# Reordering of the GpSimd weight-splitting waits (high and low parts in a 16-slot ring) and relocation of the final output stores from the SP queue to the ScalarE queue

A Trainium2 kernel in raw Bass, reviewed for correctness before it was run.

## The reference

~~~python
import math
import jax, jax.numpy as jnp
from jax import lax
import numpy as np
D_MODEL = 1024
BATCH = 1
SEQ = 1024
DEPTH = 1
PLE_DIM = 256
D_RNN = 1280
RNN_BLOCKS = 10
RNN_BLOCK_W = D_RNN // RNN_BLOCKS
CONV_W = 4
LRU_C = 8.0
HEAD_DIM = 128
HEADS_PER_GROUP = 4
ATTN_PATTERNS = ((128, 1), (512, 4), (2048, 16))
N_GROUPS = len(ATTN_PATTERNS)
ATT_W = HEADS_PER_GROUP * HEAD_DIM
QKV_W = N_GROUPS * 3 * ATT_W
N_BRANCH = 2
N_IN = 2 * D_RNN + QKV_W + ATT_W + N_BRANCH * D_MODEL
ROPE_THETA = 10000.0
EPS = 1e-6
OFF_Z_RNN = D_RNN
OFF_QKV = 2 * D_RNN
OFF_Z_ATT = OFF_QKV + QKV_W
OFF_GATES = OFF_Z_ATT + ATT_W
kernel_name = "hybrid_rglru_dilated_attn_block"
def rms_norm(x, gain):
    xf = x.astype(jnp.float32)
    var = jnp.mean(xf * xf, axis=-1, keepdims=True)
    return (xf * lax.rsqrt(var + EPS) * gain.astype(jnp.float32)).astype(x.dtype)
def rope(t, cos, sin):
    t1, t2 = jnp.split(t.astype(jnp.float32), 2, axis=-1)
    c = cos[None, :, None, None, :]
    s = sin[None, :, None, None, :]
    return jnp.concatenate([t1 * c - t2 * s, t2 * c + t1 * s], axis=-1).astype(t.dtype)
def causal_depthwise_conv(x, w, b):
    s = x.shape[1]
    xp = jnp.pad(x, ((0, 0), (CONV_W - 1, 0), (0, 0)))
    y = b[None, None, :]
    for k in range(CONV_W):
        y = y + w[k][None, None, :] * xp[:, k:k + s]
    return y
def rg_lru(x, w_a, b_a, w_x, b_x, lam):
    b, s, _ = x.shape
    xf = x.astype(jnp.float32)
    xb = xf.reshape(b, s, RNN_BLOCKS, RNN_BLOCK_W)
    r = jax.nn.sigmoid(jnp.einsum('bsni,nij->bsnj', xb, w_a.astype(jnp.float32)).reshape(b, s, D_RNN) + b_a.astype(jnp.float32))
    i = jax.nn.sigmoid(jnp.einsum('bsni,nij->bsnj', xb, w_x.astype(jnp.float32)).reshape(b, s, D_RNN) + b_x.astype(jnp.float32))
    log_a = -LRU_C * r * jax.nn.softplus(-lam.astype(jnp.float32))[None, None, :]
    a = jnp.exp(log_a)
    mult = jnp.sqrt(-jnp.expm1(2.0 * log_a))
    mult = mult.at[:, 0].set(1.0)
    u = mult * (i * xf)
    def combine(left, right):
        a_l, u_l = left
        a_r, u_r = right
        return a_l * a_r, a_r * u_l + u_r
    _, h = lax.associative_scan(combine, (a, u), axis=1)
    return h.astype(x.dtype)
def dilated_window_attention(q, k, v, window, dilation):
    b, s, h, hd = q.shape
    blk = window // dilation
    sub_len = s // dilation
    n_blk = -(-sub_len // blk)
    padded = n_blk * blk
    def sub(t):
        return t.reshape(b, sub_len, dilation, h, hd)
    qb = jnp.pad(sub(q), ((0, 0), (0, padded - sub_len), (0, 0), (0, 0), (0, 0)))
    qb = qb.reshape(b, n_blk, blk, dilation, h, hd)
    def key_blocks(t):
        tp = jnp.pad(sub(t), ((0, 0), (blk, padded - sub_len), (0, 0), (0, 0), (0, 0)))
        prev = tp[:, :padded].reshape(b, n_blk, blk, dilation, h, hd)
        cur = tp[:, blk:].reshape(b, n_blk, blk, dilation, h, hd)
        return jnp.concatenate([prev, cur], axis=2)
    kb = key_blocks(k)
    vb = key_blocks(v)
    scores = jnp.einsum('bnqchd,bnkchd->bnchqk', qb, kb,
                        preferred_element_type=jnp.float32) * (hd ** -0.5)
    qi = jnp.arange(blk)[:, None]
    kj = jnp.arange(2 * blk)[None, :]
    dist = qi + blk - kj
    key_pos = jnp.arange(n_blk)[:, None, None] * blk + kj[None] - blk
    valid = ((dist >= 0) & (dist <= blk))[None] & (key_pos >= 0)
    scores = jnp.where(valid[None, :, None, None], scores, -jnp.inf)
    m = jnp.max(scores, axis=-1, keepdims=True)
    e = jnp.exp(scores - m)
    den = jnp.sum(e, axis=-1)
    o = jnp.einsum('bnchqk,bnkchd->bnqchd', e, vb.astype(jnp.float32))
    o = o / jnp.moveaxis(den, -1, 2)[..., None]
    lse = jnp.moveaxis(m[..., 0] + jnp.log(den), -1, 2)
    o = o.reshape(b, padded, dilation, h, hd)[:, :sub_len].reshape(b, s, h, hd)
    lse = lse.reshape(b, padded, dilation, h)[:, :sub_len].reshape(b, s, h)
    return o, lse
def setup_inputs(seed: int = 0) -> dict:
    key = jax.random.key(seed)
    ks = jax.random.split(key, 24)
    f32 = jnp.float32
    def nrm(k, shape, scale):
        return jax.random.normal(k, shape, f32) * scale
    u = jax.random.uniform(ks[9], (DEPTH, D_RNN), f32, minval=0.9, maxval=0.999)
    return {
        "x": nrm(ks[0], (BATCH, SEQ, D_MODEL), 1.0),
        "p": nrm(ks[1], (DEPTH, BATCH, SEQ, PLE_DIM), 1.0),
        "norm_mix": 1.0 + nrm(ks[2], (DEPTH, D_MODEL), 0.02),
        "w_in": nrm(ks[3], (DEPTH, D_MODEL, N_IN), D_MODEL ** -0.5),
        "b_in": nrm(ks[4], (DEPTH, N_IN), 0.01),
        "conv_w": nrm(ks[5], (DEPTH, CONV_W, D_RNN), CONV_W ** -0.5),
        "conv_b": nrm(ks[6], (DEPTH, D_RNN), 0.01),
        "w_rg_a": nrm(ks[7], (DEPTH, RNN_BLOCKS, RNN_BLOCK_W, RNN_BLOCK_W), RNN_BLOCK_W ** -0.5),
        "b_rg_a": nrm(ks[8], (DEPTH, D_RNN), 0.01),
        "w_rg_x": nrm(ks[10], (DEPTH, RNN_BLOCKS, RNN_BLOCK_W, RNN_BLOCK_W), RNN_BLOCK_W ** -0.5),
        "b_rg_x": nrm(ks[11], (DEPTH, D_RNN), 0.01),
        "lru_lambda": jnp.log(u) - jnp.log1p(-u),
        "q_norm": 1.0 + nrm(ks[12], (DEPTH, N_GROUPS, HEAD_DIM), 0.02),
        "k_norm": 1.0 + nrm(ks[13], (DEPTH, N_GROUPS, HEAD_DIM), 0.02),
        "w_o_rnn": nrm(ks[14], (DEPTH, D_RNN, D_MODEL), D_RNN ** -0.5),
        "w_o_att": nrm(ks[15], (DEPTH, ATT_W, D_MODEL), ATT_W ** -0.5),
        "w_out": nrm(ks[16], (DEPTH, D_MODEL, D_MODEL), D_MODEL ** -0.5),
        "norm_ple": 1.0 + nrm(ks[17], (DEPTH, D_MODEL), 0.02),
        "w_ple_gate": nrm(ks[18], (DEPTH, D_MODEL, D_MODEL), D_MODEL ** -0.5),
        "b_ple_gate": nrm(ks[19], (DEPTH, D_MODEL), 0.01),
        "w_ple": nrm(ks[20], (DEPTH, PLE_DIM, D_MODEL), PLE_DIM ** -0.5),
    }
def reference(x, p, norm_mix, w_in, b_in, conv_w, conv_b, w_rg_a, b_rg_a, w_rg_x, b_rg_x,
              lru_lambda, q_norm, k_norm, w_o_rnn, w_o_att, w_out, norm_ple, w_ple_gate,
              b_ple_gate, w_ple):
    b, s, _ = x.shape
    pos = jnp.arange(s, dtype=jnp.float32)
    inv_freq = ROPE_THETA ** (-jnp.arange(0, HEAD_DIM, 2, dtype=jnp.float32) / HEAD_DIM)
    ang = pos[:, None] * inv_freq[None, :]
    cos, sin = jnp.cos(ang), jnp.sin(ang)
    for layer in range(DEPTH):
        hn = rms_norm(x, norm_mix[layer])
        proj = jnp.einsum('bsd,dn->bsn', hn, w_in[layer]) + b_in[layer]
        x_rnn = proj[..., :OFF_Z_RNN]
        z_rnn = proj[..., OFF_Z_RNN:OFF_QKV]
        qkv = proj[..., OFF_QKV:OFF_Z_ATT]
        z_att = proj[..., OFF_Z_ATT:OFF_GATES]
        gates = jax.nn.sigmoid(proj[..., OFF_GATES:].reshape(b, s, N_BRANCH, D_MODEL))
        xc = causal_depthwise_conv(x_rnn, conv_w[layer], conv_b[layer])
        h_rnn = rg_lru(xc, w_rg_a[layer], b_rg_a[layer], w_rg_x[layer], b_rg_x[layer], lru_lambda[layer])
        y_rnn = h_rnn * jax.nn.silu(z_rnn)
        qkv = qkv.reshape(b, s, N_GROUPS, 3, HEADS_PER_GROUP, HEAD_DIM)
        q = rms_norm(qkv[:, :, :, 0], q_norm[layer][:, None, :])
        k = rms_norm(qkv[:, :, :, 1], k_norm[layer][:, None, :])
        v = qkv[:, :, :, 2]
        q = rope(q, cos, sin)
        k = rope(k, cos, sin)
        outs, lses = [], []
        for g, (window, dilation) in enumerate(ATTN_PATTERNS):
            o_g, lse_g = dilated_window_attention(q[:, :, g], k[:, :, g], v[:, :, g], window, dilation)
            outs.append(o_g)
            lses.append(lse_g)
        wts = jax.nn.softmax(jnp.stack(lses, axis=0), axis=0)
        att = jnp.sum(wts[..., None] * jnp.stack(outs, axis=0), axis=0)
        att = att.astype(x.dtype).reshape(b, s, ATT_W)
        y_att = att * jax.nn.silu(z_att)
        yr = jnp.einsum('bsc,cd->bsd', y_rnn, w_o_rnn[layer])
        ya = jnp.einsum('bsc,cd->bsd', y_att, w_o_att[layer])
        merged = gates[:, :, 0] * yr + gates[:, :, 1] * ya
        x = x + jnp.einsum('bsd,de->bse', merged, w_out[layer])
        pe = jnp.einsum('bsk,kd->bsd', p[layer], w_ple[layer])
        pg = jax.nn.sigmoid(jnp.einsum('bsd,de->bse', rms_norm(x, norm_ple[layer]), w_ple_gate[layer]) + b_ple_gate[layer])
        x = x + pg * pe
    return x
_drawn_inputs = setup_inputs
def setup_inputs(seed=0):
    import zlib
    import numpy as np
    out = dict(_drawn_inputs(seed))
    spreads = {}
    factors = {'norm_mix': 8.0,
     'b_in': 8.0,
     'conv_b': 24.238,
     'b_rg_a': 64.0,
     'b_rg_x': 64.0,
     'q_norm': 8.0,
     'k_norm': 8.0,
     'norm_ple': 64.0,
     'b_ple_gate': 64.0,
     'p': 3.089,
     'w_ple_gate': 4.625,
     'w_ple': 3.092}
    for name, (base, spread) in spreads.items():
        noise = np.random.default_rng([zlib.crc32(name.encode()), seed]).standard_normal(out[name].shape)
        drawn = base * np.exp(spread * noise) if base else spread * noise
        out[name] = __import__('jax').numpy.asarray(drawn.astype(out[name].dtype))
    for name, factor in factors.items():
        out[name] = (out[name] * factor).astype(out[name].dtype)
    return out
~~~

## The kernel before

This version passed the check below.

Parts that the change does not touch are left out, as marked.

~~~python
from contextlib import ExitStack
import numpy as np
import concourse.bass as bass
from concourse import mybir
F32 = mybir.dt.float32
F32R = mybir.dt.float32r
ALU = mybir.AluOpType
ACT = mybir.ActivationFunctionType
P = 128
S = 1024
D = 1024
HALF = 512
NT = S // P
KD = D // P
RNN = 1280
NJ = RNN // P
CONV = 4
LRU_C = 8.0
HEADS = 4
GROUPS = 3
PLE = 256
KP = PLE // P
HD = 128
UNITS = GROUPS * HEADS
QKV = 3 * HD
EPS = 1e-6
SCALE = float(HD) ** -0.5
MASKED = -1.0e30
CLASSES = (1, 4, 8)
OFF_Z_RNN = RNN
OFF_QKV = 2 * RNN
OFF_Z_ATT = OFF_QKV + GROUPS * 3 * HEADS * HD
OFF_GATES = OFF_Z_ATT + HEADS * HD
PIECES_RNN = NJ * 2 * KD // 4
PIECES_QKV = UNITS * KD
PIECES_TAIL = (HEADS * KD + 2 * KD * KD + KD * HEADS + KD * NJ) // 4 + 2 * KD + 2 * (KD + KP)
RAW = 4
RING = 16
FIRST_QKV = PIECES_RNN
FIRST_TAIL = FIRST_QKV + PIECES_QKV
PIECES = FIRST_TAIL + PIECES_TAIL
Z_MAIN = [("gate", t, h) for t in range(12) for h in range(2)] \
    + [("z", t, h) for t in range(4) for h in range(2)] \
    + [("gate", t, h) for t in range(12, 16) for h in range(2)]
SLOTS_A = UNITS * NT
LAG_T, LAG_QK, LAG_ET, LAG_PV = 9, 11, 12, 13
N_A = 4 * NJ
N_Z = N_A + SLOTS_A
N_O = N_Z + len(Z_MAIN)
N_W = N_O + 3 * 2 * KD
N_P = N_W + 2 * NT
def has_prev(g, tile):
    return (g == 0 and tile > 0) or (g == 1 and tile % 2 == 1)
def group_rows(stat, w, g, hd):
    first = (w * SLOTS_A + (g * HEADS + hd) * NT) * P
    classes = CLASSES[g]
    return bass.AP(stat.tensor, first, [[P // classes, NT], [NT * P // classes, classes], [1, P // classes]])
def build_layer(nc, a):
    stack = ExitStack()
    with stack:
        def sem(name):
            return stack.enter_context(nc.semaphore(name))
        base = (nc.sbuf_base + 31) // 32 * 32
        def at(name, shape, dt, off):
            return nc.alloc_sbuf_tensor_at(name, shape, dt, offset=base + off)
        H, R, RW = 0, 65536, 131072
        C = RW + RAW * HALF * 4
# ... lines 68 to 77 left out
        X = C + 1440
        hn_hi = at("hn_hi", [P, KD, S], F32R, H)
        hn_lo = at("hn_lo", [P, KD, S], F32R, H + 32768)
        w_hi = at("w_hi", [P, RING, HALF], F32R, R)
        w_lo = at("w_lo", [P, RING, HALF], F32R, R + 32768)
        raw = at("raw", [P, RAW, HALF], F32, RW)
        x_nat = at("x_nat", [P, NT, D], F32, X)
        x_junk = at("x_junk", [P, D], F32, X + 32768)
# ... lines 86 to 96 left out
        w_rg = at("w_rg", [P, 2 * NJ, P], F32, X + 57376)
        qkv = at("qkv", [P, 2, NT, QKV], F32, X)
        qkT = at("qkT", [P, 2, S], F32, X + 24576)
        cossin = at("cossin", [P, 2, NT, 2, HD // 2], F32, X + 32768)
# ... lines 101 to 115 left out
        rstd_qk = at("rstd_qk", [P, NT, 2], F32, X + 67392)
        bias_qkv = at("bias_qkv", [P, 2, QKV], F32, X + 67616)
        g_out = at("g_out", [P, 2, HALF], F32, X + 67616)
        o_in = at("o_in", [P, 2, S], F32, X)
# ... lines 120 to 130 left out
        NA = 5
# ... lines 132 to 145 left out
        bias_ple = at("bias_ple", [P, D], F32, H + 40960)
        fin = at("fin", [P, 3, HALF], F32, X + 65536)
        bank = [stack.enter_context(nc.psum_tensor(f"bank{i}", [P, HALF], F32)) for i in range(8)]
        y_dram = nc.dram_tensor("y_dram", (NJ, 2, P, S), F32, kind="Internal").ap()
        o_dram = nc.dram_tensor("o_dram", (UNITS, P, S), F32, kind="Internal").ap()
        gate_dram = nc.dram_tensor("gate_dram", (2 * KD, P, S), F32, kind="Internal").ap()
        stat_dram = nc.dram_tensor("stat_dram", (2, SLOTS_A, P), F32, kind="Internal").ap()
        mw_dram = nc.dram_tensor("mw_dram", (GROUPS, HEADS * NT, P), F32, kind="Internal").ap()
        raw_in = [sem(f"raw_in{i}") for i in range(RAW)]
        hi_cut = sem("hi_cut")
        w_ready = sem("w_ready")
        w_used = sem("w_used")
        consts_in = sem("consts_in")
        wrg_in = sem("wrg_in")
# ... lines 160 to 233 left out
        xg_done = sem("xg_done")
        xgT_done = sem("xgT_done")
        xgT_hi_done = sem("xgT_hi_done")
        xgT_lo_done = sem("xgT_lo_done")
        pre_done = sem("pre_done")
        pg_done = sem("pg_done")
        pe_mul = sem("pe_mul")
        fin_done = sem("fin_done")
        fin_out = [sem(f"fin_out{i}") for i in range(3)]
        def evacuated(n):
            if n < N_A:
                j, r = divmod(n, 4)
                return (x_evac, 2 * j + r + 1) if r < 2 else (sz_done, 2 * j + r - 1)
            if n < N_Z:
                return qkv_done, n - N_A + 1
            if n < N_O:
                q = n - N_Z
                kind = Z_MAIN[q][0]
                done = sum(1 for m in Z_MAIN[:q + 1] if m[0] == kind)
                return (gate_done if kind == "gate" else za_done), done
            if n < N_W:
                return o_evac, n - N_O + 1
            if n < N_P:
                return x2_done, n - N_W + 1
            i, b = divmod(n - N_P, 2)
            return (pe_mul if b else pre_done), i + 1
        block = stack.enter_context(nc.Block())
        @block.sync
        def _(sp):
            def load(s, src, width):
                sp.dma_start(raw[:, s, 0:width], src).then_inc(raw_in[s], 16)
            for s in range(RAW):
                load(s, a["w_rnn_s"][s], HALF)
            with sp.Fori(1, PIECES_RNN // RAW) as i:
                for s in range(RAW):
                    sp.wait_ge(w_ready, RAW * i + (s + 1 - RAW))
                    load(s, a["w_rnn_s"][RAW * i + s], HALF)
            with sp.Fori(0, PIECES_QKV // RAW) as i:
                for s in range(RAW):
                    sp.wait_ge(w_ready, RAW * i + (FIRST_QKV + s + 1 - RAW))
                    load(s, a["w_qkv_s"][RAW * i + s], QKV)
            with sp.Fori(0, PIECES_TAIL // RAW) as i:
                for s in range(RAW):
                    sp.wait_ge(w_ready, RAW * i + (FIRST_TAIL + s + 1 - RAW))
                    load(s, a["w_tail_s"][RAW * i + s], HALF)
            for i in range(2 * NT):
                eh, t = divmod(i, NT)
                sp.wait_ge(fin_done, i + 1)
                sp.dma_start(a["out"][t * P:(t + 1) * P, eh * HALF:(eh + 1) * HALF],
                             fin[:, i % 3]).then_inc(fin_out[i % 3], 16)
            for r in range(3):
                sp.wait_ge(fin_out[r], 16 * len(range(r, 2 * NT, 3)))
        @block.gpsimd
        def _(pool):
            nc.gpsimd.memset(eps_t[:], EPS).then_inc(consts_set, 1)
            def cut(s, r, width, landed, piece, free):
                pool.wait_ge(raw_in[s], landed)
                if free is not None:
                    pool.wait_ge(w_used, free)
                nc.gpsimd.tensor_scalar(w_hi[:, r, 0:width], raw[:, s, 0:width], 1.0, 1.0,
                                        ALU.mult, ALU.mult).then_inc(hi_cut, 1)
                pool.wait_ge(hi_cut, piece + 1)
                nc.gpsimd.tensor_tensor(w_lo[:, r, 0:width], raw[:, s, 0:width],
                                        w_hi[:, r, 0:width].bitcast(F32), ALU.subtract).then_inc(w_ready, 1)
            def cut_ring(first, count, width):
                turns = count // RING if first >= RING else 0
                if turns > 1:
                    with pool.Fori(0, turns) as i:
                        for c in range(RING):
                            p = first + c
                            cut(p % RAW, p % RING, width, i * (16 * RING // RAW) + 16 * (p // RAW + 1),
                                i * RING + p, i * RING + (p - RING + 1))
                else:
                    turns = 0
                for p in range(first + turns * RING, first + count):
                    cut(p % RAW, p % RING, width, 16 * (p // RAW + 1), p,
                        p - RING + 1 if p >= RING else None)
            cut_ring(0, RING, HALF)
            cut_ring(RING, PIECES_RNN - RING, HALF)
            cut_ring(FIRST_QKV, PIECES_QKV, QKV)
            cut_ring(FIRST_TAIL, PIECES_TAIL, HALF)
        @block.scalar
        def _(act):
            steps = [0]
            def act_link(ins):
                steps[0] += 1
                ins.then_inc(act_step, 1)
                act.wait_ge(act_step, steps[0])
            for t in range(4):
                act.dma_start(x_nat[:, t], a["x"][t * P:(t + 1) * P, :]).then_inc(x_in[t], 16)
            for dst, src in ((ident, "ident"), (bias_in, "bias_in"), (chan, "chan"), (gain_mix, "gain_mix")):
                act.dma_start(dst[:], a[src]).then_inc(consts_in, 16)
            for t in range(4, NT):
                act.dma_start(x_nat[:, t], a["x"][t * P:(t + 1) * P, :]).then_inc(x_in[t], 16)
            act.dma_start(w_rg[:], a["w_rg"]).then_inc(wrg_in, 16)
            for u in range(2):
                act.dma_start(bias_qkv[:, u], a["bias_qkv"][u:u + 1, :].to_broadcast([P, QKV])).then_inc(bq_in[u], 16)
            act.wait_ge(consts_set, 1)
            for t in range(NT):
                act.wait_ge(x_in[t], 16)
                act_link(nc.scalar.activation(x_junk[:], x_nat[:, t], ACT.Square, accum_out=ssq_x[:, t:t + 1]))
                nc.scalar.activation(std_x[:, t:t + 1], ssq_x[:, t:t + 1], ACT.Sqrt, bias=eps_t[:],
                                     scale=1.0 / D).then_inc(x_std, 1)
            act.wait_ge(consts_in, 64)
            act_link(nc.scalar.activation(sp_t[:, 0], chan[:, 7], ACT.Abs))
            nc.scalar.activation(sp_t[:, 1], sp_t[:, 0], ACT.Exp, scale=-1.0).then_inc(lam_exp, 1)
            for n in range(2 * KD):
                h, k = divmod(n, KD)
                act.wait_ge(xT_done, n + 1)
                nc.scalar.activation(hn_hi[:, k, h * HALF:(h + 1) * HALF], bank[n % 8][:], ACT.Copy,
                                     scale=gain_mix[:, k:k + 1]).then_inc(hn_hi_done, 1)
            def spill_y(j):
                act.wait_ge(y_cut, j + 1)
                act.dma_start(y_dram[j, 0], y_hi[:].bitcast(F32)).then_inc(y_out, 16)
                act.dma_start(y_dram[j, 1], y_lo[:].bitcast(F32)).then_inc(y_out, 16)
            for j in range(NJ + 1):
                if j >= 1:
                    i = j - 1
                    if i >= 2:
                        act.wait_ge(y_done, i - 1)
                    for h in range(2):
                        act.wait_ge(proj_done, 4 * i + 3 + h)
                        nc.scalar.activation(sgbuf[:, i % 2, h * HALF:(h + 1) * HALF], bank[2 + h][:], ACT.Sigmoid,
                                             bias=bias_in[:, NJ + i:NJ + i + 1]).then_inc(z_sig, 1)
                if j < NJ:
                    if j == 0:
# ... lines 360 to 366 left out
                if j >= 1:
# ... lines 368 to 372 left out
                    for h in range(2):
                        hs = slice(h * HALF, (h + 1) * HALF)
                        nc.scalar.activation(rbuf[:, hs], bank[4 + h][:], ACT.Sigmoid,
                                             bias=chan[:, 5, i:i + 1]).then_inc(r_done, 1)
                        nc.scalar.activation(ibuf[:, i % 2, hs], bank[6 + h][:], ACT.Sigmoid,
                                             bias=chan[:, 6, i:i + 1]).then_inc(rg_read, 1)
                    act.wait_ge(r_done, 2 * i + 2)
# ... lines 380 to 391 left out
            for g in range(2):
                act.dma_start(cossin[:, g], a["cossin"][g]).then_inc(cs_in[g], 16)
            for G in range(SLOTS_A + len(Z_MAIN)):
                if G < SLOTS_A:
                    u, s = divmod(G, NT)
                    act.wait_ge(qkv_done, G + 1)
                    if G >= 1:
# ... lines 399 to 403 left out
                    if s == NT - 1:
# ... lines 405 to 409 left out
                        if u + 2 < UNITS:
                            act.dma_start(bias_qkv[:, u % 2], a["bias_qkv"][u + 2:u + 3, :].to_broadcast([P, QKV])
                                          ).then_inc(bq_in[u % 2], 16)
                if G == 6 * NT:
# ... lines 414 to 416 left out
                if 0 <= g < SLOTS_A:
                    act.wait_ge(tq_done, g + 1)
                    if g >= NT:
                        act.wait_ge(qk_done, g - NT + 2 if g % NT < NT - 1 else g - NT + 1)
                    s = g % NT
                    nc.scalar.activation(qkT[:, :, s * P:(s + 1) * P],
# ... lines 423 to 425 left out
                if 0 <= g < SLOTS_A:
                    grp, tile = g // (HEADS * NT), g % NT
                    c0 = 0 if has_prev(grp, tile) else P
                    act.wait_ge(max_done, g + 1)
                    if g >= 2:
# ... lines 431 to 434 left out
                if 0 <= g < SLOTS_A:
                    u, s = divmod(g, NT)
                    act.wait_ge(pv_done, g + 1)
                    if u >= 2 and s == 0:
# ... lines 439 to 474 left out
                for i in loads:
                    hd, g = divmod(i, GROUPS)
                    if i >= 2:
                        act.wait_ge(ow_used, i - 1)
# ... lines 479 to 482 left out
                if 0 <= q:
# ... lines 484 to 486 left out
                    if kind == "gate":
# ... lines 488 to 490 left out
                        if i >= 2:
                            act.wait_ge(gate_out[i % 2], 16 * (i // 2))
                        nc.scalar.activation(g_out[:, i % 2], bank[n % 4][:], ACT.Sigmoid,
                                             bias=bias_in[:, OFF_GATES // P + t:OFF_GATES // P + t + 1]
                                             ).then_inc(gate_done, 1)
                        act.wait_ge(gate_done, i + 1)
                        act.dma_start(gate_dram[t, :, h * HALF:(h + 1) * HALF], g_out[:, i % 2]
                                      ).then_inc(gate_out[i % 2], 16)
                    else:
                        if t >= 2 and h == 0:
                            act.wait_ge(ya_done, t - 1)
                        nc.scalar.activation(z_buf[:, t % 2, h * HALF:(h + 1) * HALF], bank[n % 4][:], ACT.Sigmoid,
                                             bias=bias_in[:, OFF_Z_ATT // P + t:OFF_Z_ATT // P + t + 1]
                                             ).then_inc(za_sig, 1)
# ... lines 505 to 512 left out
            def load_gate(i):
                stage, r = divmod(i, 2 * KD)
                d, h = divmod(r, 2)
                if i >= 3:
                    act.wait_ge(*((o_evac, i - 2) if i - 3 < n_stage else (m_sum, i - 2 - n_stage)))
                act.dma_start(g_in[:, i % 3], gate_dram[(KD if stage == 0 else 0) + d, :, h * HALF:(h + 1) * HALF]
                              ).then_inc(g_in_s[i % 3], 16)
            act.wait_ge(ya_done, HEADS)
            for i in range(3 * n_stage):
# ... lines 522 to 531 left out
                if i == 2 * n_stage:
                    act.wait_ge(proj_done, N_O + 2 * n_stage)
                    for t in (4, 5):
                        act.dma_start(x2[t][:], a["x"][t * P:(t + 1) * P, :]).then_inc(x2_in[t], 16)
                if i + 2 < 3 * n_stage:
                    load_gate(i + 2)
                if i >= 2 * n_stage:
                    d, h = divmod(i - 2 * n_stage, 2)
                    act.wait_ge(o_evac, i + 1)
                    act.wait_ge(vec_sum, i - 2 * n_stage + 1)
                    nc.scalar.activation(m_hi[:, d, h * HALF:(h + 1) * HALF], g_in[:, i % 3],
                                         ACT.Copy).then_inc(m_hi_done, 1)
            act.wait_ge(proj_done, N_W)
            act.dma_start(p_nat[:], a["p"].rearrange("(t p) k -> p t k", p=P)).then_inc(pcon_in, 16)
            for t in (6, 7):
                act.dma_start(x2[t][:], a["x"][t * P:(t + 1) * P, :]).then_inc(x2_in[t], 16)
            act.dma_start(gain_ple[:], a["gain_ple"].to_broadcast([P, D])).then_inc(pcon_in, 16)
            for t in range(NT):
                act.wait_ge(pT_done, t + 1)
                nc.scalar.activation(pT_hi[:, :, t * P:(t + 1) * P],
                                     bank[4 + t % 2][:, 0:KP * P].rearrange("p (k q) -> p k q", k=KP),
                                     ACT.Copy).then_inc(pT_hi_done, 1)
            act.dma_start(bias_ple[:], a["bias_ple"].to_broadcast([P, D])).then_inc(bple_in, 16)
            def xgT_hi(t):
                act.wait_ge(xgT_done, t + 1)
                for b in range(2):
                    nc.scalar.activation(m_hi[:, 4 * b:4 * b + 4, t * P:(t + 1) * P],
                                         bank[4 + b][:].rearrange("p (k q) -> p k q", k=4),
                                         ACT.Copy).then_inc(xgT_hi_done, 1)
            for t in range(NT):
                act.wait_ge(x2_done, NT + t + 1)
                if t == 0:
                    act.wait_ge(pT_lo_done, NT)
                act_link(nc.scalar.activation(bank[6][:], x2[t][:, 0:HALF], ACT.Square,
                                              accum_out=ssq_x[:, t:t + 1]))
                act_link(nc.scalar.activation(bank[7][:], x2[t][:, HALF:D], ACT.Square,
                                              accum_out=rstd_x[:, t:t + 1]))
                act_link(nc.scalar.activation(ssq_x[:, t:t + 1], ssq_x[:, t:t + 1], ACT.Identity,
                                              bias=rstd_x[:, t:t + 1]))
                nc.scalar.activation(std_x[:, t:t + 1], ssq_x[:, t:t + 1], ACT.Sqrt, bias=eps_t[:],
                                     scale=1.0 / D).then_inc(x2_std, 1)
                if t >= 2:
                    xgT_hi(t - 2)
            for t in (NT - 2, NT - 1):
                xgT_hi(t)
            for i in range(2 * NT):
                act.wait_ge(pre_done, i + 1)
                nc.scalar.activation(fin[:, i % 3], fin[:, i % 3], ACT.Sigmoid).then_inc(pg_done, 1)
        @block.vector
        def _(dve):
            steps = [0]
            def link(ins):
                steps[0] += 1
                ins.then_inc(vec_step, 1)
                dve.wait_ge(vec_step, steps[0])
            V = nc.vector
            for t in range(NT):
                dve.wait_ge(x_std, t + 1)
                link(V.reciprocal(rstd_x[:, t:t + 1], std_x[:, t:t + 1]))
                V.tensor_scalar(x_nat[:, t], x_nat[:, t], rstd_x[:, t:t + 1], None, ALU.mult).then_inc(x_scaled, 1)
            dve.wait_ge(lam_exp, 1)
            e, q, z, z2, sr, mx = (sp_t[:, i] for i in (1, 2, 3, 4, 5, 0))
            link(V.tensor_scalar(q, e, 2.0, None, ALU.add))
            link(V.reciprocal(z2, q))
            link(V.tensor_tensor(z, e, z2, ALU.mult))
            link(V.tensor_tensor(z2, z, z, ALU.mult))
            link(V.tensor_scalar(sr, z2, 1.0 / 15, 1.0 / 13, ALU.mult, ALU.add))
            for odd in (11, 9, 7, 5, 3, 1):
                link(V.tensor_tensor(q, sr, z2, ALU.mult))
                link(V.tensor_scalar(sr, q, 1.0 / odd, None, ALU.add))
            link(V.tensor_tensor(q, sr, z, ALU.mult))
            link(V.tensor_scalar(mx, chan[:, 7], -1.0, 0.0, ALU.mult, ALU.max))
            link(V.scalar_tensor_tensor(sr, q, 2.0, mx, ALU.mult, ALU.add))
            V.tensor_scalar(c_pos[:], sr, LRU_C, None, ALU.mult)
            V.tensor_scalar(c_neg[:], sr, -LRU_C, None, ALU.mult).then_inc(c_done, 1)
            for n in range(2 * KD):
                h, k = divmod(n, KD)
                hs = slice(h * HALF, (h + 1) * HALF)
                dve.wait_ge(hn_hi_done, n + 1)
                V.scalar_tensor_tensor(hn_lo[:, k, hs], bank[n % 8][:], gain_mix[:, k:k + 1],
                                       hn_hi[:, k, hs].bitcast(F32), ALU.mult, ALU.subtract).then_inc(hn_lo_done, 1)
            for b in range(2):
                link(V.memset(x_pad[:, b, 0:CONV - 1], 0.0))
            for j in range(NJ + 1):
                if j >= 1:
                    i = j - 1
                    for h in range(2):
                        dve.wait_ge(z_sig, 2 * i + 1 + h)
                        hs = slice(h * HALF, (h + 1) * HALF)
                        V.scalar_tensor_tensor(sgbuf[:, i % 2, hs], bank[2 + h][:], bias_in[:, NJ + i:NJ + i + 1],
                                               sgbuf[:, i % 2, hs], ALU.add, ALU.mult).then_inc(sz_done, 1)
                if j < NJ:
                    b = j % 2
# ... lines 625 to 629 left out
                    for k in (2, 1, 0):
                        ins = V.scalar_tensor_tensor(xc[:, b], x_pad[:, b, k:k + S], chan[:, k, j:j + 1], xc[:, b],
                                                     ALU.mult, ALU.add)
                        if k:
                            link(ins)
                        else:
                            ins.then_inc(xc_ready, 1)
                if j >= 1:
# ... lines 638 to 653 left out
                    link(V.tensor_copy(y_hi[:], ibuf[:, b]))
                    V.tensor_tensor(y_lo[:], ibuf[:, b], y_hi[:].bitcast(F32), ALU.subtract).then_inc(y_cut, 1)
            dve.wait_ge(y_out, 32 * NJ)
            dve.wait_ge(y_cut, NJ)
            def merge_step(i):
                hd, g = divmod(i, GROUPS)
                dve.wait_ge(ow_in[i % 2], 32 * (i // 2 + 1))
                w = wt_in[:, i % 2]
                o = o_in[:, i % 2]
                if g == 0:
                    V.tensor_tensor(att[:], o, w, ALU.mult).then_inc(ow_used, 1)
                    dve.wait_ge(ow_used, i + 1)
                else:
                    if g == 1:
                        o4 = o.rearrange("p (c n i) -> p c n i", c=4, n=2)
# ... lines 669 to 672 left out
                        for n in range(2):
                            ins = V.tensor_tensor(a4[:, :, n], a4[:, :, n], o4[:, :, n], ALU.add)
                    else:
                        o4 = o.rearrange("p (c i) -> p c i", c=8)
                        w4 = w.rearrange("p (i c) -> p c i", c=8)
# ... lines 678 to 682 left out
            dve.wait_ge(acon_in, 32)
            for G in range(SLOTS_A + len(Z_MAIN)):
                if G < SLOTS_A:
                    u, s = divmod(G, NT)
                    if s == 0:
                        dve.wait_ge(bq_in[u % 2], 16 * (u // 2 + 1))
                    dve.wait_ge(proj_done, N_A + G + 1)
                    if G >= 2 * NT:
                        dve.wait_ge(pv_done, min(G - 2 * NT + 2, SLOTS_A))
                    V.tensor_tensor(qkv[:, u % 2, s], bank[(N_A + G) % 4][:, 0:QKV], bias_qkv[:, u % 2],
                                    ALU.add).then_inc(qkv_done, 1)
                g = G - NT
                if 0 <= g < SLOTS_A:
                    u, s = divmod(g, NT)
                    grp = u // HEADS
                    if s == 0:
# ... lines 699 to 716 left out
                    link(V.tensor_tensor(qks[:, :, 1], qkn[:, :, 0], sn3, ALU.mult))
                    V.tensor_tensor(rot[:, :, 0], rot[:, :, 0], qks[:, :, 0], ALU.subtract)
                    V.tensor_tensor(rot[:, :, 1], rot[:, :, 1], qks[:, :, 1], ALU.add).then_inc(qkr_done, 1)
                g = G - LAG_QK
                if 0 <= g < SLOTS_A:
                    grp, tile = g // (HEADS * NT), g % NT
                    c0 = 0 if has_prev(grp, tile) else P
                    dve.wait_ge(qk_done, g + 1)
                    if g >= 2:
                        dve.wait_ge(exp_done, g - 1)
                    link(V.tensor_tensor_reduce(out=scores[:, g % 2, c0:], in0=bank[5][:, c0:2 * P],
                                                in1=masks[:, grp, c0:], scale=SCALE, scalar=-3.0e38,
                                                op0=ALU.add, op1=ALU.max, accum_out=row_max[:, g:g + 1]))
                    V.tensor_scalar(neg_max[:, g:g + 1], row_max[:, g:g + 1], -1.0, None,
                                    ALU.mult).then_inc(max_done, 1)
                g = G - LAG_ET
                if 0 <= g < SLOTS_A:
                    grp, tile = g // (HEADS * NT), g % NT
                    c0 = 0 if has_prev(grp, tile) else P
                    dve.wait_ge(et_done, g + 1)
                    if g >= 2:
# ... lines 738 to 743 left out
                if q == 18:
# ... lines 745 to 747 left out
                    def nat(t, g):
                        return t if g == 0 else t.rearrange("p (i c) -> p i c", c=CLASSES[g])
                    neg = [v[:, 0] for v in view]
                    dn = [v[:, 1] for v in view]
# ... lines 752 to 754 left out
                    for g in range(GROUPS):
                        ins = V.tensor_tensor(nat(merge_d[:, g], g), nat(merge_m[:], g), neg[g], ALU.subtract)
                    ins.then_inc(mdiff_done, 1)
                    dve.wait_ge(mexp_done, 1)
# ... lines 759 to 766 left out
                if q >= 0 and Z_MAIN[q][0] == "z":
# ... lines 768 to 777 left out
                    if h == 1:
# ... lines 779 to 781 left out
                        V.tensor_tensor(ya_lo[:, t], z_buf[:, t % 2], ya_hi[:, t].bitcast(F32),
                                        ALU.subtract).then_inc(ya_done, 1)
            n_stage = 2 * KD
            for i in range(3 * n_stage):
                stage, r = divmod(i, n_stage)
                d, h = divmod(r, 2)
                hs = slice(h * HALF, (h + 1) * HALF)
                n = N_O + i
# ... lines 790 to 792 left out
                if stage == 0:
                    V.tensor_tensor(msum[:, d, hs], bank[n % 4][:], gt, ALU.mult).then_inc(o_evac, 1)
                else:
                    V.tensor_tensor(gt, bank[n % 4][:], gt, ALU.mult).then_inc(o_evac, 1)
                    dve.wait_ge(o_evac, i + 1)
                    if stage == 1:
                        V.tensor_tensor(msum[:, d, hs], msum[:, d, hs], gt, ALU.add).then_inc(m_sum, 1)
                    else:
                        V.tensor_tensor(gt, msum[:, d, hs], gt, ALU.add).then_inc(vec_sum, 1)
                        dve.wait_ge(m_hi_done, i - 2 * n_stage + 1)
                        V.tensor_tensor(m_lo[:, d, hs], gt, m_hi[:, d, hs].bitcast(F32),
                                        ALU.subtract).then_inc(m_sum, 1)
            def xgT_lo(t):
                dve.wait_ge(xgT_hi_done, 2 * t + 2)
                for b in range(2):
                    V.tensor_tensor(m_lo[:, 4 * b:4 * b + 4, t * P:(t + 1) * P],
                                    bank[4 + b][:].rearrange("p (k q) -> p k q", k=4),
                                    m_hi[:, 4 * b:4 * b + 4, t * P:(t + 1) * P].bitcast(F32),
                                    ALU.subtract).then_inc(xgT_lo_done, 1)
            for i in range(2 * NT):
                eh, t = divmod(i, NT)
                n = N_W + i
                if eh == 0:
                    dve.wait_ge(x2_in[t], 16)
                dve.wait_ge(proj_done, n + 1)
                hs = slice(eh * HALF, (eh + 1) * HALF)
                V.tensor_tensor(x2[t][:, hs], bank[n % 4][:], x2[t][:, hs], ALU.add).then_inc(x2_done, 1)
                if eh == 0:
                    dve.wait_ge(pT_hi_done, t + 1)
                    V.tensor_tensor(pT_lo[:, :, t * P:(t + 1) * P],
                                    bank[4 + t % 2][:, 0:KP * P].rearrange("p (k q) -> p k q", k=KP),
                                    pT_hi[:, :, t * P:(t + 1) * P].bitcast(F32), ALU.subtract).then_inc(pT_lo_done, 1)
                else:
                    dve.wait_ge(x2_std, t + 1)
                    link(V.reciprocal(rstd_x[:, t:t + 1], std_x[:, t:t + 1]))
# ... lines 828 to 836 left out
            for i in range(2 * NT + 1):
                if i < 2 * NT:
                    eh, t = divmod(i, NT)
                    hs = slice(eh * HALF, (eh + 1) * HALF)
                    n = N_P + 2 * i
                    dve.wait_ge(proj_done, n + 1)
                    if i >= 3:
                        dve.wait_ge(fin_out[i % 3], 16 * (i // 3))
                    V.tensor_tensor(fin[:, i % 3], bank[n % 4][:], bias_ple[:, hs], ALU.add).then_inc(pre_done, 1)
                if i >= 1:
                    m = i - 1
                    eh, t = divmod(m, NT)
                    hs = slice(eh * HALF, (eh + 1) * HALF)
                    n = N_P + 2 * m + 1
                    dve.wait_ge(pg_done, m + 1)
                    dve.wait_ge(proj_done, n + 1)
                    V.tensor_tensor(fin[:, m % 3], bank[n % 4][:], fin[:, m % 3], ALU.mult).then_inc(pe_mul, 1)
                    dve.wait_ge(pe_mul, m + 1)
                    V.tensor_tensor(fin[:, m % 3], fin[:, m % 3], x2[t][:, hs], ALU.add).then_inc(fin_done, 1)
        @block.tensor
        def _(pe):
            T = nc.tensor
            seen = [0]
            def need(p):
                if p + 1 > seen[0]:
                    pe.wait_ge(w_ready, p + 1)
                    seen[0] = p + 1
            used = [0]
            def passes(out, lhs, rhs, first, last):
                ins = T.matmul(out, lhs[0], rhs[0], start=first, stop=False)
                if used[0]:
                    ins.then_inc(w_used, used[0])
                    used[0] = 0
                T.matmul(out, lhs[0], rhs[1], start=False, stop=False)
                return T.matmul(out, lhs[1], rhs[0], start=False, stop=last)
            def transposed(n, first_block, blocks, rhs_of, last_half):
                out = bank[n % 4]
                for b in range(blocks):
                    gb = first_block + b
                    p, c = divmod(gb, 4)
                    need(p)
                    cs = slice(c * P, (c + 1) * P)
                    ins = passes(out[:], (w_hi[:, p % RING, cs], w_lo[:, p % RING, cs]), rhs_of(b),
                                 b == 0, b == blocks - 1)
                    if b == blocks - 1:
                        ins.then_inc(proj_done, 1)
                        used[0] = int(last_half and c == 3)
                    elif last_half and c == 3:
                        ins.then_inc(w_used, 1)
            def hn_half(h):
                hs = slice(h * HALF, (h + 1) * HALF)
                return lambda k: (hn_hi[:, k, hs], hn_lo[:, k, hs])
            pe.wait_ge(consts_in, 64)
            for n in range(2 * KD):
                h, k = divmod(n, KD)
                pe.wait_ge(x_scaled, 4 * h + 4)
                if n >= 8:
# ... lines 894 to 920 left out
            def attention(G):
# ... lines 922 to 933 left out
                if 0 <= g < SLOTS_A:
# ... lines 935 to 937 left out
                    if g >= 1:
                        pe.wait_ge(max_done, g)
                    k0 = (tile - 1 if prev else tile) * P
                    T.matmul(bank[5][:, 0 if prev else P:2 * P], qkT[:, 0, tile * P:(tile + 1) * P],
                             qkT[:, 1, k0:(tile + 1) * P], start=True, stop=True).then_inc(qk_done, 1)
                g = G - LAG_ET
                if 0 <= g < SLOTS_A:
                    grp, tile = g // (HEADS * NT), g % NT
                    pe.wait_ge(exp_done, g + 1)
                    if g >= 1:
                        pe.wait_ge(etc_done, g)
                    for b in ((0, 1) if has_prev(grp, tile) else (1,)):
                        ins = T.transpose(bank[6][:, b * P:(b + 1) * P], probs[:, g % 2, b * P:(b + 1) * P], ident[:])
                    ins.then_inc(et_done, 1)
                g = G - LAG_PV
                if 0 <= g < SLOTS_A:
# ... lines 954 to 956 left out
                    if g >= 1:
                        pe.wait_ge(ot_done, g)
                    parts = (0, 1) if has_prev(grp, tile) else (1,)
                    for b in parts:
                        ins = T.matmul(bank[7][:, 0:P], qkv[:, u % 2, tile - 1 + b, 2 * HD:QKV],
# ... lines 962 to 970 left out
            for G in range(SLOTS_A):
# ... lines 972 to 976 left out
                for k in range(KD):
# ... lines 978 to 984 left out
                    elif s == NT - 1:
                        ins.then_inc(w_used, 1)
                if G == 0:
                    gate_products(NJ - 1)
# ... lines 989 to 1022 left out
            def natural(n, lhs, p0, rows_k, last_tile):
                for k in range(rows_k):
# ... lines 1025 to 1031 left out
                    elif last_tile:
                        ins.then_inc(w_used, 1)
            def xg_transposes(t):
                pe.wait_ge(xg_done, t + 1)
# ... lines 1036 to 1100 left out
def kernel(**inputs):
# ... lines 1102 to 1149 left out
    aps = {k[3:]: nc.dram_tensor(k, v.shape, mybir.dt.from_np(v.dtype), kind="ExternalInput").ap()
           for k, v in arrays.items()}
    aps["out"] = nc.dram_tensor("out", (S, D), F32, kind="ExternalOutput").ap()
# ... lines 1153 to 1156 left out
~~~

## The change

The weight cutter on GpSimd now does the low part of piece `p - 1` and the high part of piece `p` back to back, with the landing and slot-free waits of piece `p` taken before both. This leaves no wait between the two instructions, and the wait on `hi_cut` has a longer gap to hide in. The three phases share one `cut(p, turn)` with a per-piece width, and a single trailing `lo_part` finishes the last piece. The final stores are issued from ScalarE one step behind the sigmoid, so SP is left with only the weight stream.

~~~diff
--- before.py
+++ after.py
@@ -275,44 +275,41 @@
             with sp.Fori(0, PIECES_TAIL // RAW) as i:
                 for s in range(RAW):
                     sp.wait_ge(w_ready, RAW * i + (FIRST_TAIL + s + 1 - RAW))
                     load(s, a["w_tail_s"][RAW * i + s], HALF)
-            for i in range(2 * NT):
-                eh, t = divmod(i, NT)
-                sp.wait_ge(fin_done, i + 1)
-                sp.dma_start(a["out"][t * P:(t + 1) * P, eh * HALF:(eh + 1) * HALF],
-                             fin[:, i % 3]).then_inc(fin_out[i % 3], 16)
-            for r in range(3):
-                sp.wait_ge(fin_out[r], 16 * len(range(r, 2 * NT, 3)))
         @block.gpsimd
         def _(pool):
             nc.gpsimd.memset(eps_t[:], EPS).then_inc(consts_set, 1)
-            def cut(s, r, width, landed, piece, free):
-                pool.wait_ge(raw_in[s], landed)
-                if free is not None:
-                    pool.wait_ge(w_used, free)
-                nc.gpsimd.tensor_scalar(w_hi[:, r, 0:width], raw[:, s, 0:width], 1.0, 1.0,
+            def lo_part(p, width, done):
+                pool.wait_ge(hi_cut, done)
+                nc.gpsimd.tensor_tensor(w_lo[:, p % RING, 0:width], raw[:, p % RAW, 0:width],
+                                        w_hi[:, p % RING, 0:width].bitcast(F32), ALU.subtract).then_inc(w_ready, 1)
+            def hi_part(p, width):
+                nc.gpsimd.tensor_scalar(w_hi[:, p % RING, 0:width], raw[:, p % RAW, 0:width], 1.0, 1.0,
                                         ALU.mult, ALU.mult).then_inc(hi_cut, 1)
-                pool.wait_ge(hi_cut, piece + 1)
-                nc.gpsimd.tensor_tensor(w_lo[:, r, 0:width], raw[:, s, 0:width],
-                                        w_hi[:, r, 0:width].bitcast(F32), ALU.subtract).then_inc(w_ready, 1)
-            def cut_ring(first, count, width):
-                turns = count // RING if first >= RING else 0
+            def width_of(p):
+                return QKV if FIRST_QKV <= p < FIRST_TAIL else HALF
+            def cut(p, turn=0):
+                pool.wait_ge(raw_in[p % RAW], turn * (16 * RING // RAW) + 16 * (p // RAW + 1))
+                if p >= RING:
+                    pool.wait_ge(w_used, turn * RING + (p - RING + 1))
+                if p >= 1:
+                    lo_part(p - 1, width_of(p - 1), turn * RING + p)
+                hi_part(p, width_of(p))
+            for first, count in ((0, PIECES_RNN), (FIRST_QKV, PIECES_QKV), (FIRST_TAIL, PIECES_TAIL)):
+                alone = RING if first == 0 else 1
+                turns = (count - alone) // RING
+                for p in range(first, first + alone):
+                    cut(p)
                 if turns > 1:
-                    with pool.Fori(0, turns) as i:
+                    with pool.Fori(0, turns) as turn:
                         for c in range(RING):
-                            p = first + c
-                            cut(p % RAW, p % RING, width, i * (16 * RING // RAW) + 16 * (p // RAW + 1),
-                                i * RING + p, i * RING + (p - RING + 1))
+                            cut(first + alone + c, turn)
                 else:
                     turns = 0
-                for p in range(first + turns * RING, first + count):
-                    cut(p % RAW, p % RING, width, 16 * (p // RAW + 1), p,
-                        p - RING + 1 if p >= RING else None)
-            cut_ring(0, RING, HALF)
-            cut_ring(RING, PIECES_RNN - RING, HALF)
-            cut_ring(FIRST_QKV, PIECES_QKV, QKV)
-            cut_ring(FIRST_TAIL, PIECES_TAIL, HALF)
+                for p in range(first + alone + turns * RING, first + count):
+                    cut(p)
+            lo_part(PIECES - 1, HALF, PIECES)
         @block.scalar
         def _(act):
             steps = [0]
             def act_link(ins):
@@ -573,11 +570,19 @@
                 if t >= 2:
                     xgT_hi(t - 2)
             for t in (NT - 2, NT - 1):
                 xgT_hi(t)
-            for i in range(2 * NT):
-                act.wait_ge(pre_done, i + 1)
-                nc.scalar.activation(fin[:, i % 3], fin[:, i % 3], ACT.Sigmoid).then_inc(pg_done, 1)
+            for i in range(2 * NT + 1):
+                if i < 2 * NT:
+                    act.wait_ge(pre_done, i + 1)
+                    nc.scalar.activation(fin[:, i % 3], fin[:, i % 3], ACT.Sigmoid).then_inc(pg_done, 1)
+                if i >= 1:
+                    eh, t = divmod(i - 1, NT)
+                    act.wait_ge(fin_done, i)
+                    act.dma_start(a["out"][t * P:(t + 1) * P, eh * HALF:(eh + 1) * HALF],
+                                  fin[:, (i - 1) % 3]).then_inc(fin_out[(i - 1) % 3], 16)
+            for r in range(3):
+                act.wait_ge(fin_out[r], 16 * len(range(r, 2 * NT, 3)))
         @block.vector
         def _(dve):
             steps = [0]
             def link(ins):
~~~

## The check

The check is the build for the chip, then a run in the instruction-level simulator with its race detector on. The run must end, and the outputs must be finite and agree with the reference within bounds. The ways it can end:

A. it passes
B. a data race: two accesses to the same memory (SBUF, PSUM or DRAM) that nothing orders, a PSUM bank conflict among them
C. a semaphore race: a wait that different increments can meet, or an increment or clear that is not ordered with a wait and can change what the wait sees
D. deadlock or hang: instructions wait on each other for ever, whether the build finds the cycle, the simulator stops, or the run times out
E. NaN or inf turns up in an output or on the way
F. wrong values: finite, but they differ from the reference by more than the check allows
G. a read of memory that was never written or still holds another tile's data, or an access out of bounds
H. the build refuses the kernel: no space, an operand or instruction that the hardware rules do not allow, or a check of the builder such as low-precision accumulation
I. the chip stops the program with an error

## The review, before the run

**Instruction order on GpSimd.** The old stream was hi0, lo0, hi1, lo1 and so on. The new one runs `cut(0)` = hi0, `cut(1)` = lo0, hi1, `cut(2)` = lo1, hi2, with `lo_part(PIECES - 1, HALF, PIECES)` at the end. The order of writes is the same. Only the `raw_in` and `w_used` waits of piece p move ahead of lo(p-1). No ordering edge is lost, so the main new risk is a cycle.

**Cycle through SP.** The load of piece p waits for `w_ready` >= p-3. When `cut(p)` waits on `raw_in`, lo parts through p-2 have been issued, so `w_ready` reaches p-1. There is no cycle, including at 40 and 136, where the SP loops change source.

**Cycle through PE (least trusted place).** lo(p-1) now needs `w_used` >= p-15, so a PE that needs piece q must already have released q-14 pieces.
- QKV holds 8 pieces per unit. At unit u the released count is 40+8u, less one deferred through `used[0]`, and the highest need is 40+8u+7, so the gap is 8.
- Each `w_out` half holds 8 pieces. Each PLE half holds `KD + KP` = 10, so the gap is about 10.
- The transposed stages hold a few pieces each.
- At the end, `cut(239)` waits for 224 releases. Piece 223 is freed by the last tile of the first PLE half, which needs nothing above 229. lo(229) waits for 215 releases, the last of them from `w_out`.

All gaps are below 14. Some of the PE code is elided, so a wider window there is the residual doubt.

**Counts in `cut`.** `PIECES_RNN` = 40, `PIECES_QKV` = 96, `PIECES_TAIL` = 104, total 240.
- RNN: alone 16, 24//16 = 1 turn, so it is unrolled.
- QKV: alone 1, 95//16 = 5 turns, pieces 41..120, then 121..135 unrolled.
- Tail: alone 1, 103//16 = 6 turns, pieces 137..232, then 233..239 unrolled.

Each turn adds 16 pieces, which is +64 on a `raw_in` slot, +16 on `w_used` and +16 on `hi_cut`. The code has these as `turn * (16 * RING // RAW)` and `turn * RING`. Slots `p % RAW` and `p % RING` do not change with the turn. The wait `turn * RING + p` means hi(p-1) is complete.

**Widths.** `cut(40)` does lo(39) at 512 and hi(40) at 384, and `cut(136)` does the reverse. One piece peeled off each later phase keeps `width_of(p - 1)` constant inside the loops. No unwritten columns of `raw` or `w_hi` are read.

**Reuse of `raw`, `w_hi`, `w_lo`.** SP overwrites a raw slot after `w_ready`, which lo(p) raises after waiting for hi(p), so both readers are done. hi(p) still follows `w_used` >= p-15, and lo(p) comes later still. lo(p-1) and hi(p) may overlap on the Q7 cores, but they touch different raw and ring slots. PE sees `w_ready` >= p+1 only when both parts are written.

**Output stores.** ScalarE step i runs sigmoid i, then waits `fin_done` >= i and stores item i-1. DVE reaches `fin_done` = i once `pg_done` = i, which comes from ScalarE step i-1, so there is no cycle. DVE's bias add for item i waits on `fin_out[i % 3]` >= 16*(i//3). That store is item i-3, issued at ScalarE step i-2, before the `pre_done` wait of step i. `fin_out[r]` has one store in flight at a time. The sigmoid slot i%3 differs from the store slot (i-1)%3. The final waits are 96, 80 and 80, matching 6, 5 and 5 stores, and ScalarE now holds them.

**SP.** It ends after its last load, and GpSimd's `raw_in` waits cover every load.

**Build.** ScalarE already issues DMAs, and the loop expressions have the same form as before. The `p >= 1` and `p >= RING` tests act on Python integers.

**Numerics.** Operations and operands are unchanged, and so are the PSUM accesses.

Chances: A 94%, B 1%, C 1%, D 2%, E 0.3%, F 0.7%, G 0.3%, H 0.5%, I 0.2%.

Forecast: A.

## The result

The version passed the check.

## An earlier try

An earlier version of this change deadlocked:

~~~text
DeadlockException: Deadlock detected!
simulate(): machine quiescent with 30 timeline(s) still parked — deadlock:
  core 0 I-13672: parked on DeviceAcquire { device: Engine { engine: PE, component: WAIT_STAGE }, role: OTHER, parts: DeviceParts { mask: 65535, mode: 0 } }
  core 0 I-13672: parked on SemWait { wait: SyncWait { sync_type: semaphore, id: 210, ant_name: Some("pe_mul"), wait_mode: sem_ge_imm, wait_value: Some(3), wait_reg: None }, receive_overhead_ns: 29 }
  core 0 I-13673: parked on DeviceAcquire { device: Engine { engine: PE, component: WAIT_STAGE }, role: OTHER, parts: DeviceParts { mask: 65535, mode: 0 } }
  core 0 I-13674: parked on DeviceAcquire { device: Engine { engine: PE, component: WAIT_STAGE }, role: OTHER, parts: DeviceParts { mask: 65535, mode: 0 } }
  core 0 I-13675: parked on DeviceAcquire { device: Engine { engine: PE, component: WAIT_STAGE }, role: OTHER, parts: DeviceParts { mask: 65535, mode: 0 } }
  core 0 I-13676: parked on DeviceAcquire { device: Engine { engine: PE, component: WAIT_STAGE }, role: OTHER, parts: DeviceParts { mask: 65535, mode: 0 } }
[cut]
~~~

From that version to this one:

~~~diff
--- before.py
+++ after.py
@@ -270,25 +270,18 @@
                     load(s, a["w_rnn_s"][RAW * i + s], HALF)
             with sp.Fori(0, PIECES_QKV // RAW) as i:
                 for s in range(RAW):
                     sp.wait_ge(w_ready, RAW * i + (FIRST_QKV + s + 1 - RAW))
                     load(s, a["w_qkv_s"][RAW * i + s], QKV)
             with sp.Fori(0, PIECES_TAIL // RAW) as i:
                 for s in range(RAW):
                     sp.wait_ge(w_ready, RAW * i + (FIRST_TAIL + s + 1 - RAW))
                     load(s, a["w_tail_s"][RAW * i + s], HALF)
-            for i in range(2 * NT):
-                eh, t = divmod(i, NT)
-                sp.wait_ge(fin_done, i + 1)
-                sp.dma_start(a["out"][t * P:(t + 1) * P, eh * HALF:(eh + 1) * HALF],
-                             fin[:, i % 3]).then_inc(fin_out[i % 3], 16)
-            for r in range(3):
-                sp.wait_ge(fin_out[r], 16 * len(range(r, 2 * NT, 3)))
         @block.gpsimd
         def _(pool):
             nc.gpsimd.memset(eps_t[:], EPS).then_inc(consts_set, 1)
             def lo_part(p, width, done):
                 pool.wait_ge(hi_cut, done)
                 nc.gpsimd.tensor_tensor(w_lo[:, p % RING, 0:width], raw[:, p % RAW, 0:width],
                                         w_hi[:, p % RING, 0:width].bitcast(F32), ALU.subtract).then_inc(w_ready, 1)
             def hi_part(p, width):
                 nc.gpsimd.tensor_scalar(w_hi[:, p % RING, 0:width], raw[:, p % RAW, 0:width], 1.0, 1.0,
@@ -572,21 +565,29 @@
                                               accum_out=rstd_x[:, t:t + 1]))
                 act_link(nc.scalar.activation(ssq_x[:, t:t + 1], ssq_x[:, t:t + 1], ACT.Identity,
                                               bias=rstd_x[:, t:t + 1]))
                 nc.scalar.activation(std_x[:, t:t + 1], ssq_x[:, t:t + 1], ACT.Sqrt, bias=eps_t[:],
                                      scale=1.0 / D).then_inc(x2_std, 1)
                 if t >= 2:
                     xgT_hi(t - 2)
             for t in (NT - 2, NT - 1):
                 xgT_hi(t)
-            for i in range(2 * NT):
-                act.wait_ge(pre_done, i + 1)
-                nc.scalar.activation(fin[:, i % 3], fin[:, i % 3], ACT.Sigmoid).then_inc(pg_done, 1)
+            for i in range(2 * NT + 1):
+                if i < 2 * NT:
+                    act.wait_ge(pre_done, i + 1)
+                    nc.scalar.activation(fin[:, i % 3], fin[:, i % 3], ACT.Sigmoid).then_inc(pg_done, 1)
+                if i >= 1:
+                    eh, t = divmod(i - 1, NT)
+                    act.wait_ge(fin_done, i)
+                    act.dma_start(a["out"][t * P:(t + 1) * P, eh * HALF:(eh + 1) * HALF],
+                                  fin[:, (i - 1) % 3]).then_inc(fin_out[(i - 1) % 3], 16)
+            for r in range(3):
+                act.wait_ge(fin_out[r], 16 * len(range(r, 2 * NT, 3)))
         @block.vector
         def _(dve):
             steps = [0]
             def link(ins):
                 steps[0] += 1
                 ins.then_inc(vec_step, 1)
                 dve.wait_ge(vec_step, steps[0])
             V = nc.vector
             for t in range(NT):
~~~

## Which parts matter

Each of these was run through the same check:

- the change without its part at lines 279 to 285 (from `for i in range(2 * NT):`) of the kernel before: failed with a data race ("RaceCondition: Single-core race (core 0) / READ(fin_132) without proper synchronization with prior op WRITE(fin_132) which is Activation instruction #981, but this READ is only synchronized with Activation instructions through #977. The current op is SDMA packets on HWDGE queue of SP (qSPDynamicHW) engines 0,1,2,3,4,5,6,7,8,9,10,11,12,13,14,15 (#240 on engine 0). / Prior Instruction I-3064 : ACT Activation wait:S[pre_done]>=7 out=[dt.float32@fin_132_set:[[1536, 128], [1, 512]]] in=[dt.float32@fin_132_set:[[1536, 128], [1, 512]], 0, 1, 0] func=ActivationF")
- the change without its part at lines 289 to 314 (from `def cut(s, r, width, landed, piece, free):`) of the kernel before: passed the check
- the change without its part at lines 577 to 579 (from `for i in range(2 * NT):`) of the kernel before: deadlocked ("DeadlockException: Deadlock detected! / simulate(): machine quiescent with 30 timeline(s) still parked — deadlock: /   core 0 I-13637: parked on DeviceAcquire { device: Engine { engine: PE, component: WAIT_STAGE }, role: OTHER, parts: DeviceParts { mask: 65535, mode: 0 } }")

## Why

**Why the two halves belong together.** `lo_part(p - 1, ...)` now sits behind the waits of `cut(p)`. `w_ready` = p therefore needs `w_used` >= p - 15, where the old code needed p - 16.

That one piece matters at the end of the stream. SP loads piece 239 after `w_ready` >= 236, which is lo(235). The new `cut(236)` waits for `w_used` >= 236 - 16 + 1 = 221 before it issues lo(235). The old code asked for 220 there.

The PLE halves hold 20 of the 240 pieces, so they start at piece 220. The 221st release therefore belongs to the first PLE half. The printed release stands under `elif last_tile:`, so it comes with that half's last tile, item 7.

**The earlier try.** It had the new cutter but kept the stores on SP, after all loads in code order. The cycle by count is:
- SP stands at its last load, before its store loop, waiting for `w_ready` >= 236.
- GpSimd stands in `cut(236)`, before lo(235), waiting for the 221st `w_used`, which PE gives in item 7.
- PE is parked on `pe_mul` >= 3 (tool text). `evacuated(N_P + 5)` returns that pair. The next group on that bank is N_P + 9, the second product of item 4, which comes before item 7.
- DVE raises `pe_mul` to 3 in trip 3, below `dve.wait_ge(fin_out[i % 3], 16 * (i // 3))`. There it waits for item 0's store, which SP has not reached.

The printed part of the message shows only PE. The other three places follow from the counts, and some PE lines are left out.

**The runs decide it.** Old cutter with SP stores passed, and old cutter with ScalarE stores passed. New cutter with SP stores deadlocked, and new cutter with ScalarE stores passes. The store move passes alone; the new cutter alone deadlocks, since it needs the stores out from behind SP's last load.

**Why the cycle is gone.** ScalarE step i runs sigmoid i and then stores item i - 1 after `act.wait_ge(fin_done, i)`. DVE reaches `fin_done` = i from `pg_done` = i, which step i - 1 gave. DVE's refill of item i needs the store of item i - 3, issued at step i - 2. None of this waits on the last load, so PE reaches item 7, releases piece 220, and SP and GpSimd finish.

**Counts on `fin_out`.** Exactly one store per item may raise it. With both store loops present, item 6's wait of 32 on `fin_out[0]` is met by the two stores of item 0 alone if both have landed, so the count no longer protects the slot.

The race that was reported there is a late SP read of `fin` against the sigmoid with `pre_done` >= 7, item 6. Its numbers agree with the chain above. If ScalarE's numbers cover sigmoids and stores alike, #981 for sigmoid 6 makes #977 sigmoid 4. That is as far as the first product of PE's item 7 can vouch, through `pe_mul` >= 5. This numbering is a reading of the message, not shown directly.

With neither loop present, nothing raises `fin_out`. DVE stops at trip 3, and that run deadlocked.

**Other places, by code only.** `raw`, `w_hi` and `w_lo` keep their order: hi(p) follows `w_used` >= p - 15, and lo(p) follows `hi_cut` >= p + 1. The peeled piece (`alone`) keeps `width_of(p - 1)` constant inside the loops. Without it the tail loop's first trip position would cut lo parts at 384 of 512 columns, also in later turns (not run).

The evidence does not show how many pieces of slack remain in the left-out PE code, nor whether the new cutter is faster.

## On a chip

The new cutter puts lo(p-1) and hi(p) back to back on GpSimd with no wait between them, and the Trainium skill's page "GPSIMD Engine Reference" says consecutive Pool instructions do not hold the eight cores together. The code gives the two different `raw` and ring slots and waits on `hi_cut` before each low part, so this should hold on a chip. No chip run is shown.

## The review in hindsight

The forecast was right. The deciding steps were the count at the end of the stream ("Piece 223 is freed by the last tile of the first PLE half") together with the output-store paragraph, which showed that ScalarE's stores feed DVE without a cycle, and the remark on SP that "It ends after its last load".

One link was left unsaid. The review treated the store move as separate from the cutter, and "Cycle through SP" looked only at loads, which is all that SP holds in this version. It did not say that the move is what keeps the cutter alive. Setting the load wait `w_ready` >= 236 beside `cut(236)`'s `w_used` >= 221 would have shown that SP's last load now waits for item 7. The first stores, queued behind that load as in the earlier try, are needed before item 7 and so could not have issued in time.

It did place the least trust in the cycle through PE, which is on the loop that closed in the earlier try. The residual doubt it named was "a wider window" in PE, not SP.

## What to carry to other kernels

When a producer's signal is moved behind the next item's waits, recount the last items of the stream: one slot less slack can tie a queue's last load to work at the far end of the kernel. Then list everything that stands behind that load on the same queue, and ask whether the consumer needs any of it first. When a store moves to another engine, check that each item still raises its semaphore exactly once; here the run with both store loops raced, and the run with no store loop deadlocked.
